# A change to a kernel

A Trainium2 kernel in raw Bass. Each change is traced through the code before it is run; then its result is given, and at the end why.

## The inputs

From the reference program:

~~~python
D_MODEL = 1024
BATCH = 1
SEQ = 256
DEPTH = 2
FOX_HEADS = 8
FOX_HEAD_DIM = 64
MLA_HEADS = 8
MLA_Q_RANK = 256
MLA_KV_RANK = 128
MLA_NOPE_DIM = 64
MLA_ROPE_DIM = 32
MLA_V_DIM = 64
ROPE_THETA = 10000.0
DN_HEADS = 8
DN_HEAD_DIM = 64
DN_CONV_WIDTH = 4
DN_CHUNK = 64
D_FF = 2816
Q_BLOCK = 128
N_BRANCH = 3
NORM_EPS = 1e-6
FOX_WIDTH = FOX_HEADS * FOX_HEAD_DIM
MLA_QK_DIM = MLA_NOPE_DIM + MLA_ROPE_DIM
MLA_WIDTH = MLA_HEADS * MLA_V_DIM
DN_WIDTH = DN_HEADS * DN_HEAD_DIM
IN_WIDTHS = (FOX_WIDTH, FOX_WIDTH, FOX_WIDTH, FOX_HEADS,
             MLA_Q_RANK, MLA_KV_RANK, MLA_ROPE_DIM,
             DN_WIDTH, DN_WIDTH, DN_WIDTH, DN_WIDTH, DN_HEADS, DN_HEADS,
             N_BRANCH * D_MODEL)
N_IN = sum(IN_WIDTHS)
CTX_LEN = 256
GRID_W = 64
HEAD_DIM = 64
AXIS_DIM = HEAD_DIM // 2
ATTN_WIDTH = D_MODEL // 2
N_Q_HEADS = ATTN_WIDTH // HEAD_DIM
N_KV_HEADS = N_Q_HEADS // 4
KV_WIDTH = N_KV_HEADS * HEAD_DIM
FOURIER_WIDTH = D_MODEL // 4
FOURIER_GROUP = 64
def setup_inputs(seed=0):
    out = dict(first_inputs(seed))
    for name, value in second_inputs(seed + 1).items():
        if name != "x":
            out[name + "_2"] = value
    return out
def setup_inputs(seed=0):
    import zlib
    import numpy as np
    out = dict(_drawn_inputs(seed))
    spreads = {}
    factors = {'mla_q_norm': 3.885,
     'ctx_2': 3.888,
     'norm1_g_2': 8.0,
     'norm2_g_2': 4.58,
     'q_norm_g_2': 8.0,
     'k_norm_g_2': 8.0,
     'gmlp_v_g_2': 8.0,
     'b_spatial_2': 8.0}
    for name, (base, spread) in spreads.items():
        noise = np.random.default_rng([zlib.crc32(name.encode()), seed]).standard_normal(out[name].shape)
        drawn = base * np.exp(spread * noise) if base else spread * noise
        out[name] = jnp.asarray(drawn.astype(out[name].dtype))
    for name, factor in factors.items():
        out[name] = (out[name] * factor).astype(out[name].dtype)
    return out
~~~

## The kernel

This version passes the check below. Parts that the changes do not touch are left out, as marked.

~~~python
from contextlib import ExitStack
import numpy as np
import concourse.bass as bass
from concourse import mybir
F32 = mybir.dt.float32
BF16 = mybir.dt.bfloat16
I32 = mybir.dt.int32
ALU = mybir.AluOpType
ACT = mybir.ActivationFunctionType
AX_X = mybir.AxisListType.X
EXP_LN = "natural_log_exp_and_others"
P = 128
T = 256
# ... lines 14 to 76 left out
MUS = {"one": 2 * FFN_MU, "ctx": TWO_MU, "twoa": TWO_MU, "two": TWO_MU}
# ... lines 78 to 85 left out
    out, seen, at = {}, {}, 0
# ... lines 87 to 101 left out
def one_order():
# ... lines 103 to 106 left out
    def dz(quarter):
        return [("part", ("dz", 0, 1, quarter, quarter + 1))]
# ... lines 109 to 162 left out
    at, out, uses = 0, {}, [0, 0, 0]
# ... lines 164 to 195 left out
    def __init__(self, handle, counts, first=0):
        counts.setdefault("twoa", counts.get("two", 0))
        self.handle, self.counts, self.start, at = handle, counts, {}, first
# ... lines 199 to 201 left out
    def at(self, c, k):
        return self.handle, self.counts.get(c.sec, 0) * c.turn + (self.start[c.sec] + k)
# ... lines 204 to 206 left out
def build(nc, stream, x_in, ctx_in, cond, positions, vec1, vec2, bada, consts, tables, out):
    with ExitStack() as ctx:
        def sb(name, shape, dt=F32):
            return ctx.enter_context(nc.sbuf_tensor(name, shape, dt))
        def sem(name):
            return ctx.enter_context(nc.semaphore(name))
# ... lines 213 to 301 left out
        spot = ctx.enter_context(nc.psum_tensor("spots", [P, 6, 512], F32))
# ... lines 303 to 306 left out
        w_bank, v_bank = spot[:, 4, 0:T], spot[:, 5, 0:T]
# ... lines 308 to 315 left out
        p1_done, p2_done, p4_done, p5_done, p6_done, p7_done = (signal(f"product{i}_done", **MUS) for i in (1, 2, 4, 5, 6, 7))
        p3_done = signal("product3_done", SLOTS, **MUS)
        sums_made = signal("weight_sums_made", **{k: 4 * n for k, n in MUS.items()})
        c1_kept, u2_kept, u4_kept = (signal(f"{n}_kept", **MUS) for n in ("c1", "u2", "u4"))
        c11_made, c21_made = (signal(f"{n}_made", 1, **MUS) for n in ("c11", "c21"))
        c22_made = signal("c22_made", **MUS)
        x_taken = signal("chain_bank_taken", 2, **MUS)
        x_diffs = signal("input_differences_made", one=8, ctx=4, two=4)
# ... lines 324 to 428 left out
        def by_tokens(c, k):
            return c.sec == "one" and k < FFN_UP
# ... lines 431 to 444 left out
        def _(sp):
# ... lines 446 to 448 left out
            for signal_ in (*lin_taken, *spot_taken, spot_ready, c11_made, c21_made):
                sp.sem_inc(signal_.handle, 1)
            base = 0
            for sec, (turns, groups) in SECTIONS.items():
                keys_at, size = STREAM["kv"]
                keys_at = base + keys_at["kuv", 0]
                base += size if sec == "twoa" else 0
# ... lines 456 to 512 left out
                if turns == 1:
                    for n in range(len(groups)):
                        load(n, base, before(Place(sec), n))
                        if (sec, n) == ("twoa", 1):
                            load_keys()
                else:
                    for l in range(turns):
                        for n in range(len(groups)):
                            load(n, l * size + base, before(Place(sec, l), n))
                            if (sec, l, n) == ("one", 0, 1):
                                load_small()
                base += turns * size
# ... lines 525 to 582 left out
        def _(pe):
# ... lines 584 to 617 left out
                else:
                    pe.wait_ge(*res_sums.at(c, i + 1))
                if context or added_up(c, i):
                    late = ()
                elif i == 0 and c.sec != "one" and c.sec != "cload":
                    late = (4, 5, 6, 7)
                else:
                    late = (6, 7, 4, 5)
                if c.sec == "one" or i != 1:
                    mm = pe.matmul(banks[:, 0, 0:T], ones[:, :], ctx_part if context else part[:, :], start=True, stop=not late,
                                   skip_group_check=True)
                for n, kt in enumerate(late):
                    if c.sec == "load":
                        pe.wait_ge(*res_squares.at(c, 2))
                    elif c.sec == "cload":
                        pe.wait_ge(*res_squares.at(Place("one", DEPTH - 1), 9 + n // 2))
                    elif late[0] == 4:
                        pe.wait_ge(*res_squares.at(c, square_base(c, i) + 3 + n // 2))
                    else:
                        pe.wait_ge(*res_squares.at(c, square_base(c, i) + 2 + n // 2))
                    mm = pe.matmul(banks[:, 0, 0:T], ones[:, :], sq[:, kt, :], start=False, stop=(n == len(late) - 1),
                                   skip_group_check=True)
                mm.then_inc(spot_ready.handle, 1)
            def ada_sums(c, i):
                banks = free_spot(c, ("ada", i))
                pe.wait_ge(cond_made, 1)
                pe.wait_ge(*ada_loaded.at(c, 16 * (i + 1)))
                for kt in range(KD):
                    for q in range(4):
                        w = vqv[:, kt * 512:kt * 512 + 512].rearrange("p (m c) -> p m c", m=4)[:, :, 32 * q:32 * q + 32]
                        mm = pe.matmul(banks[32 * q:32 * q + 32, 0, 0:P], cond_s[:, kt, :], w, start=(kt == 0),
                                       stop=(kt == KD - 1))
                mm.then_inc(spot_ready.handle, 1)
            def multiply(c, which):
                count, up = MUS[c.sec] // len(MU_GROUP[c.sec]), mu_up(c)
                base = count * which
                norms = 2 * KD * which if c.sec == "one" else KD
                before = (which or c.sec != "one")
                pe.wait_ge(*lin_taken[0].at(c, halves[c.sec] if before else 0))
                if not (c.sec == "one" and which):
                    pe.wait_ge(*lin_taken[1].at(c, halves[c.sec] if before else 0))
                pe.wait_ge(*spot_taken[2].at(c, SPOT_USES[c.sec][2] if before else 0))
                def quarter(dst, weights, n, moving, first, rows_=False):
                    if rows_:
                        for kt in range(n):
                            mm = pe.matmul(dst.rearrange("p (m c) -> p m c", m=2), moving(kt), weights[:, :, kt, :], start=(first and kt == 0),
                                           stop=(kt == n - 1), skip_group_check=True)
                        return mm
                    for m in range(2):
                        for kt in range(n):
                            mm = pe.matmul(dst[:, m * P:m * P + P], weights[:, m, kt, :], moving(kt),
                                           start=(first and m == 0 and kt == 0), stop=(kt == n - 1), skip_group_check=True)
                    return mm
                def normed_tile(k, kt, tile):
                    if k == 0:
                        whole = kt >= 4 and c.sec == "one" and c.turn and not which
                        pe.wait_ge(*normed.at(c, norms + (KD if whole else kt + 1)))
                    return tile
                def raw(k):
                    n_group = MU_GROUP[c.sec][which] + k
                    opening = (c.sec, c.turn, n_group) == ("one", 0, 0)
                    if opening:
                        pe.wait_ge(piece_here[0], 16)
                    else:
                        pe.wait_ge(*loaded[n_group % SLOTS].at(c, loads_before(SECTIONS[c.sec][1], n_group) * 16))
                    (a11, a12, _, _), n = mu_quarters(c, which, k), mu_half(c, k)
                    moving = mu_moving(c, which, k)
                    if k >= up:
                        units = DOWN_HALF if c.sec == "one" else (2,) * 4
                        chunk = (k - up) % len(units)
                        pe.wait_ge(*hidden_made.at(c, up * which + sum(units[:chunk + 1])))
                    pe.wait_ge(*x_taken.at(c, base + k - 1))
                    if k == 1 and c.sec == "one" and which:
                        pe.wait_ge(*lin_taken[1].at(c, halves[c.sec]))
                    quarter(mu_bank(c, which, k), a11, n, lambda kt: normed_tile(k, kt, moving(kt)[0][:, 0:P]), True, by_tokens(c, k)
                            ).then_inc(p1_done.handle, 1)
                    if opening:
                        pe.wait_ge(piece_here[1], 16)
                    pe.wait_ge(*c11_made.at(c, base + k))
                    quarter(w_bank, a12, n, lambda kt: normed_tile(k, 4 + kt, moving(kt)[1][:, 0:P]), True, by_tokens(c, k)
# ... lines 698 to 718 stand in the diff
                def end(k):
# ... lines 720 to 725 stand in the diff
                    pe.wait_ge(*sums_made.at(c, 4 * (base + k) + 4))
                    quarter(mu_bank(c, which, k), a12, n, lambda kt: moving(kt)[1][:, P:T], False, by_tokens(c, k)
                            ).then_inc(p3_done.handle, 1)
                raw(0)
                for k in range(count):
                    middle(k)
                    if c.sec == "one" and k in ada_units(c, which):
                        ada_sums(c, ADAS * which + ada_units(c, which).index(k))
                    if (c.sec, k) == ("ctx", FINAL_SUM):
                        square_sums(c, 2)
                    if k + 1 < count:
                        raw(k + 1)
                    elif c.sec in ("ctx", "twoa"):
                        sum_begun(c)
                    end(k)
                if c.sec == "twoa" or (which and last_layer(c)):
                    pe.wait_ge(*c21_made.at(c, base + count))
                    square_sums(c, 2 if c.sec == "one" else 1)
                    if c.sec == "one":
                        square_sums(Place("cload"), 0)
            def plain(c, name, i, part):
                u, _ = unit(c, name, i, part)
                w = group(c, "uqkv" if name in UQKV else name, i)
                w = w[:, {"uk": 2048, "uv": 2560}.get(name, 0):]
                dst = free_unit(c, u)
                if name == "lat":
                    pe.wait_ge(*x_taken.at(c, FFN_MU - 1 + part))
                    for m in range(2):
                        for n, kt in enumerate((0, 1, 2, 3, 6, 7, 4, 5)):
                            if (part, m) == (0, 0):
                                pe.wait_ge(*normed.at(c, KD + n + 1))
                            col = kt * 512 + (2 * part + m) * P
                            mm = pe.matmul(dst[:, m * T:m * T + T], w[:, col:col + P], mix_in[:, kt, :], start=(n == 0),
                                           stop=(n == KD - 1))
                        if (part, m) == (0, 1):
                            pe.wait_ge(*c21_made.at(c, FFN_MU))
                            square_sums(c, 0)
                elif name == "fv":
                    for kt in range(KD):
                        mm = pe.matmul(dst, act[:, kt, part * P:part * P + P], w[:, kt * 512:kt * 512 + 512],
                                       start=(kt == 0), stop=(kt == KD - 1))
                elif name == "uv":
                    mm = pe.matmul(dst, latn[:, 2, part * P:part * P + P], w[:, 0:512], start=True, stop=True)
                else:
                    k, width, rhs = {"uq": (2, 1024, latn), "uk": (1, 512, latn[:, 2:3, :])}.get(name, (KD, 512, act))
                    if name == "uq" and part == 0:
                        pe.wait_ge(*lat_made.at(c, 1))
                    for m in range(2):
                        mm = product(dst[:, m * T:m * T + T], w, k, width, (2 * part + m) * P, rhs,
                                     (mix_normed, c, 0) if (name, part, m) == ("fq", 0, 0) else None)
                mm.then_inc(lin_ready.handle, 1)
            def dense_part(c, name, i, part, first, end):
                u, bank = unit(c, name, i, part)
                w = group(c, name, i)
                dst = lin[:, bank, :] if first else free_unit(c, u)
                for quarter in range(first, end):
                    m, k0 = quarter // 2, 4 * (quarter % 2)
                    for kt in range(k0, k0 + 4):
                        col = kt * 512 + (2 * part + m) * P
                        mm = pe.matmul(dst[:, m * T:m * T + T], w[:, col:col + P], act[:, kt, :], start=(kt == 0),
                                       stop=(kt == KD - 1), skip_group_check=True)
                if end == 4:
                    mm.then_inc(lin_ready.handle, 1)
            def latnorm(c):
                banks = free_spot(c, ("latnorm", 0))
                pe.wait_ge(*squares.at(c, 1))
                pe.matmul(banks[:, 0, 0:T], ones[:, :], sq[:, 0, :], start=True, stop=False)
                pe.matmul(banks[:, 0, 0:T], ones[:, :], sq[:, 1, :], start=False, stop=True)
                pe.matmul(banks[:, 0, T:2 * T], ones[:, :], sq[:, 2, :], start=True, stop=True
                          ).then_inc(spot_ready.handle, 1)
            def rows(c):
                banks = free_spot(c, ("rowcols", 0))
                pe.wait_ge(*rows_done.at(c, 1))
                for t in range(TT):
                    tok = slice(t * P, t * P + P)
                    pe.matmul(banks[:, 0, t * 48:t * 48 + 16], row[ROWA:ROWA + ROWS, 4, tok],
                              cst[ROWA:ROWA + ROWS, ROWA:ROWA + ROWS], start=True, stop=True)
                    pe.matmul(banks[:, 0, t * 48 + 16:t * 48 + 32], row[ROWA:ROWA + ROWS, 5, tok],
                              cst[ROWA:ROWA + ROWS, ROWA:ROWA + ROWS], start=True, stop=True)
                for t in range(TT):
# ... lines 806 to 1219 left out
            def two(c, order):
                for step, i in order:
# ... lines 1222 to 1228 left out
                    elif step == "csum":
                        pe.wait_ge(*c21_made.at(Place("ctx"), TWO_MU))
# ... lines 1231 to 1251 left out
        def _(act_e):
# ... lines 1253 to 1278 left out
            def keep_raw(c, which, base, k):
                e_.wait_ge(*p1_done.at(c, base + k + 1))
# ... lines 1281 to 1292 left out
            def multiply(c, which):
                count, up = MUS[c.sec] // len(MU_GROUP[c.sec]), mu_up(c)
                base = count * which
                downs = len(DOWN_HALF) if c.sec == "one" else 4
                def keep_c1(k):
                    keep_raw(c, which, base, k)
# ... lines 1299 to 1322 left out
                for k in range(count):
                    e_.wait_ge(*p6_done.at(c, base + k + 1))
# ... lines 1325 to 1327 left out
                    if by_tokens(c, k):
# ... lines 1329 to 1332 left out
                        e_.wait_ge(*c11_made.at(c, base + k + 1))
                        gate_half(k, 0, c11)
                    e_.wait_ge(*p5_done.at(c, base + k + 1))
# ... lines 1336 to 1364 left out
                    if k < up:
                        if c.sec == "one":
                            e_.wait_ge(*p3_done.at(c, base + k + 1))
                            gate_half(k, 1, mu_bank(c, which, k))
                        else:
                            e_.wait_ge(*p3_done.at(c, base + k + 1))
# ... lines 1371 to 1374 left out
                    if k == up + downs and c.sec != "two":
                        e_.wait_ge(*x_taken.at(c, base + up + downs))
# ... lines 1377 to 1383 left out
                e_.wait_ge(*x_taken.at(c, base + count))
# ... lines 1385 to 1648 left out
        def _(ve):
# ... lines 1650 to 1676 left out
                ve.tensor_tensor(sq[:, 0:2, :], sq[:, 0:2, :], sq[:, 2:4, :], ALU.add)
                ve.drain()
                ve.tensor_tensor(part[:, :], sq[:, 0, :], sq[:, 1, :], ALU.add).then_inc(res_sums.handle, 1)
            def ada_bias(c, i):
                banks, free = wait_spot(c, ("ada", i))
                ve.wait_ge(bias_here, 16)
                m = bass.ds(c.turn * (4 * ADA_TURN) + 4 * i, 4)
                ve.transpose(ada_s[:, i % 2, 0:P], banks[:, 0, 0:P]).then_inc(free, 1)
                ve.drain()
                turned = ada_s[:, i % 2, 0:P].rearrange("p (m j) -> p m j", m=4)[:, :, 0:2]
                ve.tensor_tensor(mod[:, m, :], turned, bias_a[:, m].unsqueeze(2).to_broadcast([P, 4, 2]), ALU.add)
            def scale_of(tok, tiles):
                r = rstd[:, tok]
                return r.unsqueeze(1).to_broadcast([P, tiles, tok.stop - tok.start])
            def halves_of(tile):
                return tile.rearrange("p (m t) -> p m t", m=2)
            def angles():
                ve.wait_ge(consts_here, 16)
                ve.wait_ge(pos_here, 16)
                ve.tensor_copy(angle[:, 3, :], angle[:, 2, :].bitcast(I32))
                ve.drain()
                ve.tensor_scalar(angle[:, 3, :], angle[:, 3, :], cst[:, C_FREQ:C_FREQ + 1], None, ALU.mult)
                ve.drain()
                ve.tensor_scalar(angle[:, 4, :], angle[:, 3, :], 1 / TURN, None, ALU.mult)
                ve.drain()
                ve.tensor_scalar(angle[:, 4, :], angle[:, 4, :], ROUND, None, ALU.add)
                ve.drain()
                ve.tensor_scalar(angle[:, 4, :], angle[:, 4, :], ROUND, None, ALU.subtract)
                ve.drain()
            def folded_angles():
                for piece in TURN_PARTS:
                    ve.scalar_tensor_tensor(angle[:, 3, :], angle[:, 4, :], -piece, angle[:, 3, :], ALU.mult, ALU.add)
                    ve.drain()
                ve.tensor_scalar(angle[:, 0, :], angle[:, 3, :], HALF_TURN, -HALF_TURN, ALU.min, ALU.max)
                ve.drain()
                ve.scalar_tensor_tensor(angle[:, 1, :], angle[:, 0, :], -1.0, angle[:, 0, :], ALU.mult, ALU.max)
                ve.drain()
                ve.tensor_scalar(angle[:, 1, :], angle[:, 1, :], -1.0, QUARTER_TURN, ALU.mult, ALU.add).then_inc(turn_here, 1)
            def copy_constants():
                ve.tensor_copy(identb[:, :], ident)
                ve.tensor_copy(causal[:, :], cst[:, C_CAUSAL:C_CAUSAL + P])
                ve.tensor_copy(delta_mask[:, :], cst[:, C_DELTA:C_DELTA + P])
                for n in range(len(LEVELS)):
                    wide = C_LEVEL + n * P
                    ve.tensor_tensor(cst[:, C_LEVEL + n * CHUNK:C_LEVEL + (n + 1) * CHUNK], cst[:, wide:wide + CHUNK],
                                     cst[:, wide + CHUNK:wide + P], ALU.add)
                    ve.drain()
                ve.tensor_tensor(stacked, ident[:, 0:CHUNK], ident[:, CHUNK:P], ALU.add)
                ve.drain().then_inc(consts_made, 1)
            def early_sums(c, which, k):
                n_group = MU_GROUP[c.sec][which] + k
                a11, _, a21, a22 = mu_quarters(c, which, k)
                ve.wait_ge(*loaded[n_group % SLOTS].at(c, loads_before(SECTIONS[c.sec][1], n_group) * 16))
                ve.tensor_tensor(mu_sum(c, k), a21, a22, ALU.add).then_inc(sums_made.handle, 1)
                ve.tensor_tensor(a21, a11, a21, ALU.subtract).then_inc(sums_made.handle, 1)
            def multiply(c, which):
                count, up = MUS[c.sec] // len(MU_GROUP[c.sec]), mu_up(c)
                base = count * which
                downs = len(DOWN_HALF) if c.sec == "one" else 4
                first = c.sec == "one"
                next_layer = Place("one", c.turn + 1) if first and which and not last_layer(c) else None
                res = residual(c)[0]
                def sum_two(k):
                    a11 = mu_quarters(c, which, k)[0]
                    ve.drain()
                    ve.wait_ge(*p1_done.at(c, base + k + 1))
                    ve.tensor_tensor(a11, mu_sum(c, k), a11, ALU.subtract).then_inc(sums_made.handle, 1)
                def sum_four(k):
                    a11, a12, _, _ = mu_quarters(c, which, k)
                    ve.drain()
                    ve.wait_ge(*p2_done.at(c, base + k + 1))
                    ve.tensor_tensor(a12, a12, a11, ALU.subtract).then_inc(sums_made.handle, 1)
                def add_to(tiles, tok, src, m0):
                    if first:
                        return ve.scalar_tensor_tensor(res[:, m0:m0 + tiles, tok], src, 0.5, res[:, m0:m0 + tiles, tok],
                                                       ALU.mult, ALU.add)
                    for m in range(tiles):
                        ins = ve.scalar_tensor_tensor(res[:, m0 + m, tok], src[:, m, :], cur_of[c.sec][:, 40 + m0 + m:41 + m0 + m],
                                                      res[:, m0 + m, tok], ALU.mult, ALU.add)
                    return ins
# ... lines 1757 to 1762 stand in the diff
                    ve.wait_ge(*vec_here.at(c, 16))
                    ve.wait_ge(x_here[0], 16)
                    gained(act, V_FFN1, range(4))
                    ve.wait_ge(x_here[1], 16)
                    gained(act, V_FFN1, range(4, KD))
                    add_four(Place("load"), 0)
                    ve.drain()
                    first_difference()
                    ve.drain()
                    second_difference()
                    for piece in piece_here:
                        ve.wait_ge(piece, 16)
                    early_sums(c, 0, 0)
                elif first:
                    second_difference()
                else:
                    norm_two(c, 1, range(7))
                    ve.wait_ge(*normed.at(c, KD + 4))
                    first_difference()
                    norm_two(c, 1, range(7, KD))
# ... lines 1783 to 1789 stand in the diff
                        ve.wait_ge(*late_sums.at(before, i + 1))
                    else:
                        wait_spot(before, ("sum", i))
                ve.tensor_tensor(t4, high[:, :, tok0], t2, ALU.subtract).then_inc(x_diffs.handle, 1)
                sum_four(0)
                h1, h2, h4 = h_diff["one" if first else "two"]
                def differences(k):
                    ve.wait_ge(*h_moved.at(c, up * which + k + 1))
                    a, b = hT[:, 2 * k, :], hT[:, 2 * k + 1, :]
                    ve.tensor_tensor(h1[:, k, :], a[:, tok1], a[:, tok0], ALU.subtract)
                    ve.tensor_tensor(a[:, tok1], b[:, tok1], a[:, tok1], ALU.subtract)
                    ve.drain()
                    ve.tensor_tensor(h2[:, k, :], b[:, tok1], h1[:, k, :], ALU.subtract)
                    ve.drain()
                    ve.tensor_tensor(h4[:, k, :], b[:, tok0], h2[:, k, :], ALU.subtract).then_inc(hidden_made.handle, 1)
                def token_factors():
                    ve.wait_ge(*res_rstd.at(c, 2 * which))
                    ve.wait_ge(consts_here, 16)
                    ve.tensor_tensor(diagonal, rstd[:, :].rearrange("p (t c) -> p t c", t=TT),
                                     ident.unsqueeze(1).to_broadcast([P, TT, P]), ALU.mult)
                    ve.drain()
                    ve.tensor_reduce(token_rstd, diagonal, AX_X, ALU.add).then_inc(token_rstds.handle, 1)
                for k in range(count):
                    x_bank = mu_bank(c, which, k)
                    m0 = 4 * ((k - up) // downs)
                    ve.wait_ge(*p2_done.at(c, base + k + 1))
                    ve.wait_ge(*c1_kept.at(c, base + k + 1))
                    ve.tensor_tensor(c11, w_bank, c1s[k % 2], ALU.add).then_inc(c11_made.handle, 1)
                    if k == 0 and first:
                        token_factors()
                    if k >= up:
                        ve.drain()
                        add_to(2, tok0, halves_of(c11), m0)
                    if k + 1 < count:
                        early_sums(c, which, k + 1)
                    ve.wait_ge(*u4_kept.at(c, base + k + 1))
                    ve.wait_ge(*p7_done.at(c, base + k + 1))
                    ve.tensor_tensor(c2[:, :, tok1], halves_of(v_bank), halves_of(u4s[k % 2]), ALU.add
                                     ).then_inc(c22_made.handle, 1)
                    if k + 1 < count:
                        sum_two(k + 1)
                    elif next_layer:
                        early_sums(next_layer, 0, 0)
                    if first and 1 <= k <= up:
                        differences(k - 1)
                    ve.wait_ge(*u2_kept.at(c, base + k + 1))
                    ve.wait_ge(*p4_done.at(c, base + k + 1))
                    ve.tensor_tensor(c2[:, :, tok0], halves_of(v_bank), halves_of(u2s[k % 2]), ALU.add
                                     ).then_inc(c21_made.handle, 1)
                    if k + 1 < count:
                        sum_four(k + 1)
                    if k >= up:
                        ve.drain()
                        ins = add_to(2, slice(0, T), c2, m0 + 2)
                        if k == count - 1:
                            ins.then_inc(low_made.handle, 1)
                            if first and which == 0:
                                ve.drain()
                                gained(mix_in, V_MIX, (6, 7))
                            elif next_layer:
                                ve.drain()
                                gained(act, V_FFN1, (6, 7))
                        ve.wait_ge(*p3_done.at(c, base + k + 1))
                        add_to(2, tok1, halves_of(x_bank), m0).then_inc(x_taken.handle, 1)
                        if k == up + downs and c.sec != "two":
                            add_four(c, (2 * which) if first else 1)
                            if first and which == 0:
                                gained(mix_in, V_MIX, range(4))
                            elif next_layer:
                                ve.wait_ge(*vec_here.at(next_layer, 16))
                                gained(act, V_FFN1, range(4))
                                ve.drain()
                                first_difference()
                        if k == count - 1 and first and which == 0:
                            ve.drain()
                            gained(mix_in, V_MIX, (4, 5))
                        elif k == count - 1 and next_layer:
                            ve.drain()
                            gained(act, V_FFN1, (4, 5))
                    elif first:
# ... lines 1870 to 1880 left out
                    else:
# ... lines 1882 to 1888 left out
                        ve.tensor_tensor(h1[:, d, :], a[:, :, tok1], a[:, :, tok0], ALU.subtract).then_inc(x_taken.handle, 1)
                        ve.tensor_tensor(a[:, :, tok1], b[:, :, tok1], a[:, :, tok1], ALU.subtract)
                        ve.drain()
                        ve.tensor_tensor(h2[:, d, :], b[:, :, tok1], h1[:, d, :], ALU.subtract)
                        ve.drain()
                        ve.tensor_tensor(h4[:, d, :], b[:, :, tok0], h2[:, d, :], ALU.subtract).then_inc(hidden_made.handle, 1)
# ... lines 1895 to 1942 left out
            def rows(c):
# ... lines 1944 to 1959 left out
                ve.tensor_tensor(row[a, 3, :].rearrange("p (c i) -> p c i", c=CHUNKS), chunks,
                                 chunks[:, :, CHUNK - 1:CHUNK].to_broadcast([ROWS, CHUNKS, CHUNK]), ALU.subtract)
# ... lines 1962 to 2064 left out
            def first_inverse(c):
                level_mask(0)
                ve.drain()
                ve.tensor_tensor(all_mats(inv_t), stacked.unsqueeze(1).to_broadcast([P, 16, CHUNK]), all_mats(b_m),
                                 ALU.subtract).then_inc(level_made.handle, 1)
# ... lines 2070 to 2075 left out
            def level(c, s):
                def less(i, dst):
                    banks, free = wait_spot(c, ("level", s), i)
                    flat = dst.rearrange("p t e q c -> p t (e q c)")
                    ve.tensor_tensor(flat, flat, banks, ALU.subtract).then_inc(free, 1)
# ... lines 2081 to 2087 left out
            def scan_v(c, k):
                banks, free = wait_spot(c, ("scan_v", k))
                half = slice(HD * (k % 2), HD * (k % 2) + HD)
                ve.tensor_tensor(vnew[half, :], kbe[half, k // 2, :], banks[half, 0, :], ALU.subtract).then_inc(free, 1)
# ... lines 2092 to 2127 left out
            def first_difference():
                low = act[:, 0:4, :]
                return ve.tensor_tensor(x_diff[0], low[:, :, P:T], low[:, :, 0:P], ALU.subtract).then_inc(x_diffs.handle, 1)
# ... lines 2131 to 2340 left out
    for at, name in ((V_FFN1, "ffn1_norm"), (V_MIX, "mix_norm"), (V_FFN2, "ffn2_norm"), (V_BGATE, "b_gate"),
                     (V_QN, "mla_q_norm"), (V_KVN, "mla_kv_norm")):
# ... lines 2343 to 2366 left out
    for at in (0, 16, 64, 80):
# ... lines 2368 to 2385 left out
    at = np.stack([n // 64, n % 64]).astype(np.float32)
# ... lines 2387 to 2432 left out
~~~

## The check

Each version is built for the chip and then run in the instruction-level simulator with its race detector on. The run must end, and the outputs must be finite and agree with the reference within bounds. A version can fail by a data race, a semaphore race, a deadlock, NaN or inf, wrong values, a read of memory that it has not written, or a refusal by the build. The simulator fills memory that was never written with NaN and refuses most reads of bytes that still belong to an earlier tile.

## Change 1, to the kernel above

~~~diff
--- before.py
+++ after.py
@@ -698,21 +698,25 @@
                             ).then_inc(p2_done.handle, 1)
                     if opening:
                         square_sums(*input_sum(c, which))
+                def seventh(k, a21, n, moving):
+                    if k == 0:
+                        pe.wait_ge(*x_diffs.at(c, 4 * which + 2))
+                    pe.wait_ge(*c21_made.at(c, base + k))
+                    quarter(v_bank, a21, n, lambda kt: moving(kt)[0][:, P:T], True, by_tokens(c, k)).then_inc(p7_done.handle, 1)
                 def middle(k):
                     (a11, _, a21, _), n = mu_quarters(c, which, k), mu_half(c, k)
                     moving, (t1, t2, _) = mu_moving(c, which, k), mu_diffs(c, k)
                     if k == 0:
-                        pe.wait_ge(*x_diffs.at(c, 4 * which + 2))
+                        seventh(k, a21, n, moving)
+                        pe.wait_ge(*x_diffs.at(c, 4 * which + 3))
                     pe.wait_ge(*c1_kept.at(c, base + k + 1))
                     pe.wait_ge(*sums_made.at(c, 4 * (base + k) + 3))
                     quarter(mu_bank(c, which, k), a11, n, lambda kt: t2[:, moving(kt)[2], :], False, by_tokens(c, k)
                             ).then_inc(p6_done.handle, 1)
                     if k == 0 and c.sec == "one" and (c.turn or which):
                         square_sums(*input_sum(c, which))
-                    if k == 0:
-                        pe.wait_ge(*x_diffs.at(c, 4 * which + 4))
-                    pe.wait_ge(*c21_made.at(c, base + k))
-                    quarter(v_bank, a21, n, lambda kt: moving(kt)[0][:, P:T], True, by_tokens(c, k)).then_inc(p7_done.handle, 1)
+                    if k:
+                        seventh(k, a21, n, moving)
                     pe.wait_ge(*u2_kept.at(c, base + k + 1))
                     quarter(mu_bank(c, which, k), mu_sum(c, k), n, lambda kt: t1[:, moving(kt)[2], :], False,
                             by_tokens(c, k)).then_inc(p5_done.handle, 1)
@@ -720,6 +724,8 @@
                     (_, a12, _, a22), n = mu_quarters(c, which, k), mu_half(c, k)
                     moving, (_, _, t4) = mu_moving(c, which, k), mu_diffs(c, k)
                     pe.wait_ge(*c22_made.at(c, base + k + 1))
+                    if k == 0:
+                        pe.wait_ge(*x_diffs.at(c, 4 * which + 4))
                     quarter(v_bank, a22, n, lambda kt: t4[:, moving(kt)[2], :], False, by_tokens(c, k)
                             ).then_inc(p4_done.handle, 1)
                     pe.wait_ge(*u4_kept.at(c, base + k + 1))
@@ -1757,6 +1763,7 @@
                 t1, t2, t4 = x_diff
                 low, high, tok0, tok1 = act[:, 0:4, :], act[:, 4:8, :], slice(0, P), slice(P, T)
                 def second_difference():
+                    ve.tensor_tensor(low[:, :, tok1], high[:, :, tok1], low[:, :, tok1], ALU.subtract).then_inc(x_diffs.handle, 1)
                     ve.tensor_tensor(t2, high[:, :, tok1], t1, ALU.subtract).then_inc(x_diffs.handle, 1)
                 ve.drain()
                 if first and which == 0 and c.turn == 0:
@@ -1783,7 +1790,6 @@
                     ve.wait_ge(*normed.at(c, 2 * KD))
                     second_difference()
                 sum_two(0)
-                ve.tensor_tensor(low[:, :, tok1], high[:, :, tok1], low[:, :, tok1], ALU.subtract).then_inc(x_diffs.handle, 1)
                 if first and which == 0:
                     before, i = input_sum(c, which)
                     if added_up(before, i):
~~~

### Trace

1. The diff, hunk by hunk.
- PE, new `seventh(k, a21, n, moving)`: holds product 7. It reads weight quarter `a21` and moving `low[:, tok1]`, writes `v_bank` (spot 5), and uses semaphores `x_diffs`, `c21_made`, `p7_done`.
- PE, `middle(0)`: `seventh` now precedes product 6. The product 6 gate moves from `x_diffs` +2 to +3. For k > 0, `seventh` stays at the old place.
- PE, `end(0)`: gains a wait for `x_diffs` +4 ahead of product 4 (`t4`).
- VE, `second_difference`: the in-place update of `low[:, :, tok1]` now comes first, then `t2`.
- VE, after `sum_two(0)`: the old update is removed.

2. Do the `x_diffs` counts still fit? For turn 0, which 0, `first_difference` gives 1, the low update 2, `t2` 3, `t4` 4. Product 7 waits 2, product 6 waits 3 and product 4 waits 4. Product 5 reads `t1` (count 1), and PE has by then passed 3. With which = 1 the values are 5 to 8 and the waits 6, 7, 8, within `one=8`. ctx and two use 1 to 4 of their 4. The counts close.

3. Does the earlier in-place update spoil `t1`? `first_difference` reads `low[:, :, P:T]` and is followed by `ve.drain()` in the opening branch. The `elif first` branch follows the `ve.drain()` at the head. The last branch waits for `normed` 2 * KD, but the body that increments `normed` is left out, so its ordering is not settled here. `t2` reads `high` and `t1`, not `low`, so it has no dependence on the instruction now placed before it.

4. Does a PE product still need the raw `low` tok1? Product 1 takes `moving(kt)[0][:, 0:P]`, product 2 takes `moving(kt)[1][:, 0:P]`, and product 3 takes `moving(kt)[1][:, P:T]`, the high tiles. Only product 7 reads low tok1, and it wants the updated value. No conflict appears among these.

5. Is `v_bank` free when product 7 opens it early? `multiply` waits for `spot_taken[2]`, and `seventh` retains `c21_made.at(c, base + k)`. Product 7 opens with `first` True both before and after, and product 4 adds to it later with the `c22_made` wait kept. Product 6 uses `mu_bank`, a different destination. Swapping 6 and 7 mixes no accumulation group.

6. What orders the weights of product 7? `a21` is not the loaded quarter. `early_sums` rewrites it on VE: `ve.tensor_tensor(a21, a11, a21, ALU.subtract).then_inc(sums_made.handle, 1)`, the second of four increments for unit k. Formerly product 7 followed product 6, whose wait `sums_made.at(c, 4 * (base + k) + 3)` covered that write. For k = 0 product 7 now stands ahead of that wait, and `seventh` has no `sums_made` wait of its own. Question: does another wait cover it?

7. Opening unit, c.sec "one", turn 0, which 0, k 0. VE order is `first_difference()` (1), drain, `second_difference()` (2 and 3), then waits on `piece_here`, then `early_sums(c, 0, 0)` (sums 1 and 2), then `sum_two(0)`. So `x_diffs` reaches 2 before the `a21` write is even issued. It cannot stand for that write.

8. PE's other waits up to this point: `piece_here[0]`, `x_taken`, `c11_made.at(c, 0)`, `piece_here[1]`, and those in `square_sums` for the load sum. `c11_made` starts at 1 from the `sem_inc` on SP, so base 0 can be met without VE. The printed `square_sums` waits are `res_sums`, incremented by `add_four` before `first_difference`, and `res_squares`. Neither follows `early_sums`. `c21_made.at(c, 0)` is also pre-incremented. Part of the head of `square_sums` is left out, but no printed wait there follows the `a21` write.

9. Result for those bytes: VE waits for every piece and runs an add, then the subtract into `a21`, while PE may load `a21` as stationary weights. The engines have separate streams and, per the Trainium skill's architecture page, synchronize only through semaphores. The read and the write of `a21` are unordered. PE could load the raw quarter, a mixture, or the difference.

10. A middle unit, k = 3: `seventh` runs after product 6 and its `sums_made` 4 * (base + 3) + 3, which covers the `a21` write. The last unit behaves likewise. Only k = 0 is exposed.

11. Could moving the waits make a cycle? VE's `sum_two(0)` waits for `p1_done`, issued in `raw(0)` before `seventh`. `sum_four(0)` waits for `p2_done`, also in `raw(0)`, and the `t4` instruction stands before it. PE's `x_diffs` +4 in `end(0)` depends on neither product 4 nor later ones. VE's `c22_made` needs `p7_done` and `u4_kept`, and `p7_done` merely comes sooner. No cycle appears in the printed lines.

12. Weighing: the difference counts, banks and progress hold. The lost cover of `sums_made` over `a21` in the opening unit is a missing order on every schedule, and it is met in the first product 7. Wrong values could follow, but the detector should report the unordered pair first. The forecast is a data race on the `a21` weight quarter between VE's subtract and PE's product 7.

Verdict before the run: it fails with a data race (chance of passing: 4 in 100).

### Result

The version failed with a data race.

~~~text
RaceCondition: Single-core race (core 0)
READ(weights0) without proper synchronization with prior op WRITE(weights0) that updates first_weight_piece2_here to 16, but this READ only waited on first_weight_piece2_here >= 0. The prior op is SDMA packets on HWDGE queue of SP (qSPDynamicHW) engines 0,1,2,3,4,5,6,7,8,9,10,11,12,13,14,15 (#4 on engine 0).
Prior Instruction I-67 :  SP DMACopy out=[dt.float32@weights0_set+256:[[4096, 128], [512, 4], [1, 256]]] in=[dt.float32@stream_set+256:[[4096, 128], [512, 4], [1, 256]]] queue=qSPDynamicHW mode=Copy oob_is_err=True cce_op=AluOpType.bypass single_packet=False ant_dge_precooked=True  update:S[first_weight_piece2_here]+=16
Current Instruction I-582 :  PE Matmult wait:S[c21_made]>=1 out=[dt.float32@spots_set+2560:[[3072, 128], [1, 256]]] in=[dt.float32@weights0_set+256:[[4096, 128], [1, 256]], dt.float32@normed_set+128:[[2048, 128], [1, 128]]] start_tensor_calc=True stop_tensor_calc=False tile_size=(128, 128) tile_position=(0, 0) 
~~~

## Trying a fix

Steps 6 to 9 found the missing `sums_made` wait. I-582 is the first matmul of product 7, reading `weights0` at +256. The named write is I-67, third piece DMA, whose count of 16 only VE awaits, ahead of `early_sums`. Count +2 covers both writes.

~~~diff
--- before.py
+++ after.py
@@ -702,4 +702,5 @@
                     if k == 0:
                         pe.wait_ge(*x_diffs.at(c, 4 * which + 2))
+                        pe.wait_ge(*sums_made.at(c, 4 * (base + k) + 2))
                     pe.wait_ge(*c21_made.at(c, base + k))
                     quarter(v_bank, a21, n, lambda kt: moving(kt)[0][:, P:T], True, by_tokens(c, k)).then_inc(p7_done.handle, 1)
~~~

The second `sums_made` increment of unit 0 comes from the subtract into `a21`, which VE issues after waiting for all pieces, so one wait orders product 7 behind the DMA and the subtract. `early_sums` needs nothing from product 7, so no cycle appears. The third increment comes from VE after a drain, so overshoot is safe. The remaining risk is the earlier in-place update of `low`, should a left-out reader of the raw half exist; that seems small. Chance of passing: 88 in 100.

The patched version passed the check.

The pass confirms that the added wait closes the order for the opening product 7; the patched version was not run on a chip. It cures the fault and keeps product 7 ahead of product 6, giving up only a start before VE's subtract. "only VE awaits" holds for the printed lines; left-out ones are not shown. In later layers' first units `early_sums(next_layer, 0, 0)` already precedes `second_difference()`, so the wait is redundant there.

## Why change 1 failed

The deciding rule is that a read on one engine needs a semaphore path from a write that another engine's DMA makes; the message shows that this READ had none, and the Trainium skill's DMA page adds that only the full completion count means the data has landed. Before the change, product 6's wait for `sums_made` +3 stood ahead of product 7 and supplied that path through VE. Product 7's own wait for `x_diffs` +4 supplied it too, because VE issues `t4` after `early_sums(c, 0, 0)` and the drain in `sum_two(0)`; the change lowered that wait to +2, which VE reaches before `early_sums`. A chip would be harmed: PE could read bytes not yet landed, or the unsubtracted quarter.

The trace in hindsight. Steps 6 and 7 decided it. Step 12 is false in "a data race on the `a21` weight quarter between VE's subtract and PE's product 7" as the pair reported: the message names the SP copy as the earlier write. Step 7 saw VE's piece waits, but step 8 never counted that PE's list lacks the third piece. Step 8's list of PE's other waits is also incomplete: it leaves out `lin_taken`, `spot_taken[2]` and the `normed` waits of `normed_tile`. The message shows that none of them covered the third piece. Step 9 is false in "PE may load `a21` as stationary weights": in the opening unit `quarter` works by tokens, so it passes the tokens as the stationary operand and streams `a21` as the moving one, though the missing order is the same. Step 10 is too wide in "Only k = 0 is exposed" if read for every layer: from turn 1 on, with which 0, VE runs `early_sums(next_layer, 0, 0)` before `second_difference()`, so `x_diffs` +2 covers the subtract. VE's subtract is a second unordered writer in the opening unit, with no report of its own; the patched version orders both. Steps 3 and 8 left doubts on omitted lines: the message settles that nothing in the head of `square_sums` covered the third piece, and the pass shows no fault from step 3's `normed` ordering in the simulator.

To carry over. When a matmul is moved ahead of a neighbour, list the neighbour's waits that covered it and any wait of its own that is lowered, and trace each operand back to its DMA as well as its last compute writer, including a piece whose arrival reached the engine only through another engine's semaphore.
